# A change to a kernel

A Trainium2 kernel in Tile. Each change is traced through the code before it is run; then its result is given, and at the end why.

## The inputs

From the reference program:

~~~python
D_MODEL = 2048
BATCH = 1
SEQ = 256
DEPTH = 1
CHUNK = 64
CONV_W = 3
D_CONV = D_MODEL
N_HEADS = 16
N_KV_HEADS = 4
HEAD_DIM = 128
GROUP = N_HEADS // N_KV_HEADS
D_ATTN = N_HEADS * HEAD_DIM
D_KV = N_KV_HEADS * HEAD_DIM
IDX_HEADS = 16
IDX_DIM = 64
IDX_W_SCALE = (IDX_HEADS * IDX_DIM) ** -0.5
TOPK_MAX = 256
Q_BLOCK = 128
D_FF = 5632
ALPHA = (2.0 * DEPTH) ** 0.25
BETA = (8.0 * DEPTH) ** -0.25
LN_EPS = 1e-5
N_MOD = 6
_IN_SIZES = (D_CONV, D_CONV, D_CONV,
             D_ATTN, D_KV, D_KV,
             IDX_HEADS * IDX_DIM, IDX_DIM, IDX_HEADS,
             D_MODEL, D_MODEL)
D_IN = sum(_IN_SIZES)
kernel_name = "hybrid_shortconv_dsa_convffn_deepnorm_adaln"
_first_inputs = setup_inputs
_narrow_inputs = setup_inputs
~~~

The reference program's inputs, by name, type and shape:

~~~text
x: float32 [1, 256, 2048]
c: float32 [1, 2048]
w_cond: float32 [1, 2048, 12288]
b_cond: float32 [1, 12288]
w_in: float32 [1, 2048, 14416]
conv_a: float32 [1, 3, 2048]
idx_kn_g: float32 [1, 64]
idx_kn_b: float32 [1, 64]
w_a: float32 [1, 2048, 2048]
w_b: float32 [1, 2048, 2048]
w_o: float32 [1, 2048, 2048]
ln1_g: float32 [1, 2048]
ln1_b: float32 [1, 2048]
w_up: float32 [1, 2048, 11264]
conv_f: float32 [1, 3, 5632]
w_down: float32 [1, 5632, 2048]
ln2_g: float32 [1, 2048]
ln2_b: float32 [1, 2048]
~~~

## The kernel

This version passes the check below. Lines that stand in the diff are not repeated here, as marked.

~~~python
from contextlib import ExitStack
import numpy as np
import concourse.bass as bass
import concourse.tile as tile
from concourse import mybir
from concourse._compat import with_exitstack
from concourse.masks import make_identity
F32 = mybir.dt.float32
F32R = mybir.dt.float32r
AF = mybir.ActivationFunctionType
ALU = mybir.AluOpType
AX = mybir.AxisListType
P = 128
D = 2048
S = 256
KB = D // P
NT = S // P
G4 = 4
DFF = 5632
NFF = DFF // P
FF1 = 24
HEADS, KVH, HD = 16, 4, 128
IH, IDIM = 16, 64
TOPK = 64
CHUNK = 64
EPS = 1e-5
ALPHA = 2.0 ** 0.25
LOGIT_SCALE = HD ** -0.5
IDX_SCALE = (IH * IDIM) ** -0.5
# ... lines 30 to 37 stand in the diff
    PSUM = bass.MemoryType.PSUM
    const = ctx.enter_context(tc.tile_pool(name="const", bufs=1))
    wts = ctx.enter_context(tc.tile_pool(name="wts", bufs=1))
    acts = ctx.enter_context(tc.tile_pool(name="acts", bufs=1))
    tmp = ctx.enter_context(tc.tile_pool(name="tmp", bufs=1))
    psum = ctx.enter_context(tc.tile_pool(name="psum", bufs=1, space=PSUM))
    def row(ap, n0, n):
        return bass.AP(tensor=ap.tensor, offset=ap.offset + n0, ap=[[0, P], [1, n]])
    def act(name, dt=F32):
        return acts.tile([P, G4, S], dt, tag="act", bufs=25, name=name)
    def bank(name):
        return psum.tile([P, 512], F32, tag="mm", bufs=5, name=name)
    def abank(name):
        return psum.tile([P, 512], F32, tag="at", bufs=3, name=name)
    def raw(src, width=D):
        r = wts.tile([P, D], F32, tag="raw", bufs=4, name="raw")
        nc.sync.dma_start(r[:, :width], src)
        return r
    def unit(src, width=D):
        r = raw(src, width)
        hi = wts.tile([P, D], F32R, tag="hi", bufs=3, name="hi")
        nc.scalar.copy(hi[:, :width], r[:, :width])
        lo = wts.tile([P, D], F32R, tag="lo", bufs=3, name="lo")
        nc.vector.tensor_sub(lo[:, :width], r[:, :width], hi[:, :width].bitcast(F32))
        return hi, lo
    def split(hi, lo, x):
        nc.scalar.copy(hi, x)
        nc.vector.tensor_sub(lo, x, hi.bitcast(F32))
    class Split:
        def __init__(self, name, n=KB):
            self.name, self.hi, self.lo, self.n = name, [], [], n
        def parts(self, b):
            g, i = divmod(b, G4)
            if g == len(self.hi):
# ... lines 72 to 113 stand in the diff
    def cond(p, k):
        r = raw(t["w_cond"][p * KB + k])
        nc.vector.scalar_tensor_tensor(
            r, r, 1.0, c_b, op0=ALU.mult, op1=ALU.mult, accum_out=mod[:, p, k:k + 1])
        one = 0.0 if p in (0, 3) else 1.0
        nc.vector.tensor_scalar(
            mod[:, p, k:k + 1], mod[:, p, k:k + 1], bcond[:, p, k:k + 1], one,
            op0=ALU.add, op1=ALU.add)
    later = [(p, k) for p in (2, 3, 4, 5) for k in range(KB)]
    credit = [0.0]
    def background(rate):
        credit[0] += rate
        while credit[0] >= 1.0 and later:
# ... lines 127 to 231 stand in the diff
            per = 512 // nk
            lg = act("lg").rearrange("p a b -> p (a b)")[:, :4 * nk].rearrange("p (a b) -> p a b", a=4)
            for h0 in range(0, 4, per):
                ps = abank("lg")
                for i in range(per):
                    nc.tensor.matmul(
                        ps[:, i * nk:(i + 1) * nk], q[g][:, h0 + i, n * P:(n + 1) * P],
                        kT[:, g, :nk], start=True, stop=True)
                nc.vector.scalar_tensor_tensor(
                    lg[:, h0:h0 + per, :], ps.rearrange("p (a b) -> p a b", a=per), LOGIT_SCALE,
                    off[n][:, None, :].to_broadcast([P, per, nk]), op0=ALU.mult, op1=ALU.add)
            mx = tmp.tile([P, 4], F32, tag="mx", bufs=2, name="mx")
            nc.vector.tensor_reduce(mx, lg, axis=AX.X, op=ALU.max, negate=True)
            sm = tmp.tile([P, 4], F32, tag="sm", bufs=2, name="sm")
            for i in range(4):
                nc.scalar.activation(lg[:, i, :], lg[:, i, :], AF.Exp, bias=mx[:, i:i + 1],
                                     accum_out=sm[:, i:i + 1])
            nc.vector.reciprocal(sm, sm)
            for i in range(4):
                nc.vector.tensor_scalar_mul(lg[:, i, :], lg[:, i, :], sm[:, i:i + 1])
            po = abank("o")
            for k in range(n + 1):
                ps = abank("pT")
                for i in range(4):
                    nc.tensor.transpose(ps[:, i * P:(i + 1) * P], lg[:, i, k * P:(k + 1) * P], ident)
                pT = tmp.tile([P, 512], F32, tag="rl", bufs=3, name="pT")
                nc.scalar.copy(pT, ps)
# ... lines 259 to 362 stand in the diff
        nc.sync.dma_start(gr[:, 1, :], row(t["ln1_b"], c * 512, 512))
# ... lines 364 to 395 stand in the diff
                else:
# ... lines 397 to 410 stand in the diff
def _rows(w):
# ... lines 412 to 429 stand in the diff
        "w_b": _columns(a["w_b"][0]),
        "w_o": _rows(a["w_o"][0]),
        "ln1_cols": np.stack([a["ln1_g"][0], a["ln1_b"][0]]).reshape(2, KB, P).transpose(2, 0, 1),
        "ln1_g": a["ln1_g"][0],
        "ln1_b": a["ln1_b"][0],
        "w_up": _columns(a["w_up"][0]),
        "conv_f": a["conv_f"][0].reshape(3, NFF, P).transpose(2, 1, 0),
        "w_down": _rows(a["w_down"][0]),
        "ln2_g": a["ln2_g"][0],
        "ln2_b": a["ln2_b"][0],
    }
def build(shapes):
    import concourse.bacc as bacc
# ... lines 443 to 449 stand in the diff
    from concourse.bass_utils import run_bass_kernel_spmd
    arrays = {n: np.ascontiguousarray(v) for n, v in _layout({k: np.asarray(v) for k, v in inputs.items()}).items()}
    nc = build({n: v.shape for n, v in arrays.items()})
    r = run_bass_kernel_spmd(nc, [{f"in_{n}": v for n, v in arrays.items()}], core_ids=[0])
    return r.results[0]["out"].reshape(1, S, D)
~~~

## The check

Each version is built for the chip and then run in the instruction-level simulator with its race detector on. The run must end, and the outputs must be finite and agree with the reference within bounds. A version can fail by a data race, a semaphore race, a deadlock, NaN or inf, wrong values, a read of memory that it has not written, or a refusal by the build. The simulator fills memory that was never written with NaN and refuses most reads of bytes that still belong to an earlier tile. Tile gives a tile its slot at its first write; tiles of one tag take their slots in the order in which the code first writes them, while other ready work may be reordered; a deadlock over slots is found when the kernel is built.

## Change 1, to the kernel above

~~~diff
--- before.py
+++ after.py
@@ -30,8 +30,13 @@
 NEG = -3.0e38
 TAKEN = -3.3e38
 OFF = -1.0e37
+POOL1, POOL3, AH2, AH3, L3, L4 = 0,0,8,15,2,2
+PACE = 1,1,1,1,0
+NA = 8
+NSEG = 16
+SEGS = ((0, 2, 0, NA, 512), (2, 4, 0, NA, 512), (0, 4, NA, 16, 512), (4, 9, 0, 16, 256), (9, 16, 0, 16, 256))
 C_B, C_C, C_H, C_Q, C_K, C_V, C_QI, C_KI, C_GA, C_GB = (
-    0, 2048, 4096, 6144, 8192, 8704, 9216, 10240, 10240, 12288)
+    0, 2048, 4096, 6144, 8192, 8704, 9216, 10240, 10320, 12368)
 @with_exitstack
 def hybrid_block(ctx: ExitStack, tc: tile.TileContext, t, out):
     nc = tc.nc
@@ -72,42 +77,44 @@
                 self.hi.append(act(f"{self.name}h{g}", F32R))
                 self.lo.append(act(f"{self.name}l{g}", F32R))
             return self.hi[g][:, i, :], self.lo[g][:, i, :]
-    def wstat(ps, w, x, m=P):
-        hi, lo = w
+    def wstat(pss, ws, x, m=P):
         for k in range(KB):
             xh, xl = x.parts(k)
-            wh, wl = hi[:, k * m:(k + 1) * m], lo[:, k * m:(k + 1) * m]
-            nc.tensor.matmul(ps, wh, xh, start=k == 0, stop=False)
-            nc.tensor.matmul(ps, wh, xl, start=False, stop=False)
-            nc.tensor.matmul(ps, wl, xh, start=False, stop=k == KB - 1)
-    def xstat(ps, w, x, b0, first, last):
-        hi, lo = w
-        for i in range(G4):
-            xh, xl = x.parts(b0 + i)
-            wh, wl = hi[:, i * 512:(i + 1) * 512], lo[:, i * 512:(i + 1) * 512]
-            a, z = first and i == 0, last and i == G4 - 1
-            for n in range(NT):
-                s = slice(n * P, (n + 1) * P)
-                nc.tensor.matmul(ps[n], xh[:, s], wh, start=a, stop=False)
-                nc.tensor.matmul(ps[n], xh[:, s], wl, start=False, stop=False)
-                nc.tensor.matmul(ps[n], xl[:, s], wh, start=False, stop=z)
+            for ps, (hi, lo) in zip(pss, ws):
+                wh, wl = hi[:, k * m:(k + 1) * m], lo[:, k * m:(k + 1) * m]
+                nc.tensor.matmul(ps, wh, xh, start=k == 0, stop=False)
+                nc.tensor.matmul(ps, wh, xl, start=False, stop=False)
+                nc.tensor.matmul(ps, wl, xh, start=False, stop=k == KB - 1)
+    def xstat(ps, ws, x, b0, first, last):
+        for n in range(NT):
+            s = slice(n * P, (n + 1) * P)
+            for j, (hi, lo) in enumerate(ws):
+                for i in range(G4):
+                    xh, xl = x.parts(b0 + j * G4 + i)
+                    wh, wl = hi[:, i * 512:(i + 1) * 512], lo[:, i * 512:(i + 1) * 512]
+                    a = first and j == 0 and i == 0
+                    z = last and j == len(ws) - 1 and i == G4 - 1
+                    nc.tensor.matmul(ps[n], xh[:, s], wh, start=a, stop=False)
+                    nc.tensor.matmul(ps[n], xh[:, s], wl, start=False, stop=False)
+                    nc.tensor.matmul(ps[n], xl[:, s], wh, start=False, stop=z)
+    def groups(n, last):
+        return [(g, 1) for g in range(n)] if not last else [(g, 1) for g in range(n - 3)] + [(n - 3, 3)]
+    def row_of(cols, dst):
+        for g in range(4):
+            ps = abank("row")
+            for i in range(4):
+                k = 4 * g + i
+                nc.tensor.transpose(ps[:, i * P:(i + 1) * P], cols[:, k:k + 1].to_broadcast([P, P]), ident)
+            nc.scalar.copy(dst[g], ps)
+    c_col = const.tile([P, KB], F32)
+    nc.sync.dma_start(c_col, t["c"])
+    nc.scalar.activation(c_col, c_col, AF.Silu)
+    ident = const.tile([P, P], F32)
+    make_identity(nc, ident)
     c_b = tmp.tile([P, D], F32, tag="row", name="c_b")
-    nc.sync.dma_start(c_b, row(t["c"], 0, D))
-    nc.scalar.activation(c_b, c_b, AF.Silu)
+    row_of(c_col, [c_b[:, g * 512:(g + 1) * 512] for g in range(4)])
     bcond = const.tile([P, 6, KB], F32)
     nc.sync.dma_start(bcond, t["b_cond"])
-    ident = const.tile([P, P], F32)
-    make_identity(nc, ident)
-    conv_a = const.tile([P, KB, 3], F32)
-    nc.sync.dma_start(conv_a, t["conv_a"])
-    conv_f = const.tile([P, NFF, 3], F32)
-    nc.sync.dma_start(conv_f, t["conv_f"])
-    ln1 = const.tile([P, 2, KB], F32)
-    nc.sync.dma_start(ln1, t["ln1_cols"])
-    idx_gb = const.tile([P, 2, 2], F32)
-    nc.vector.memset(idx_gb, 0.0)
-    for j in range(2):
-        nc.sync.dma_start(idx_gb[64 * j:64 * j + 64, j, :], t["idx_gb"])
     mhalf = const.tile([P, 1], F32)
     nc.vector.memset(mhalf, -0.5)
     mod = const.tile([P, 6, KB], F32)
@@ -127,105 +134,189 @@
             credit[0] -= 1.0
             cond(*later.pop(0))
     u = Split("u")
-    for g in range(KB // G4):
-        xt = act(f"xt{g}")
-        nc.sync.dma_start(xt, t["x_t"][g])
-        for i in range(G4):
-            k = g * G4 + i
-            cond(0, k)
-            cond(1, k)
-            nc.vector.tensor_scalar(
-                xt[:, i, :], xt[:, i, :], mod[:, 1, k:k + 1], mod[:, 0, k:k + 1],
-                op0=ALU.mult, op1=ALU.add)
-            split(*u.parts(k), xt[:, i, :])
+    xt = {}
+    def modulated(k):
+        g, i = divmod(k, G4)
+        cond(0, k)
+        cond(1, k)
+        if i == 0:
+            xt[g] = act(f"xt{g}")
+            nc.sync.dma_start(xt[g], t["x_t"][g])
+        x, (hi, lo) = xt[g][:, i, :], u.parts(k)
+        nc.scalar.activation(x, x, AF.Identity, scale=mod[:, 1, k:k + 1], bias=mod[:, 0, k:k + 1])
+        nc.scalar.copy(hi, x)
+        nc.gpsimd.tensor_sub(lo, x, hi.bitcast(F32))
     def proj(c0, name):
         ps = bank(name)
-        wstat(ps[:, :S], unit(t["w_in"][c0]), u)
+        wstat([ps[:, :S]], [unit(t["w_in"][c0])], u)
         return ps
-    kw = tmp.tile([P, S], F32, tag="t1k", bufs=4, name="kw")
-    ps = bank("kw")
-    wstat(ps[:80, :S], unit(t["w_ki"], KB * 80), u, 80)
-    nc.scalar.copy(kw[:80], ps[:80, :S])
-    qi = [act(f"qi{g}") for g in range(2)]
-    for j in range(8):
-        ps = proj((C_QI) // P + j, "qi")
-        nc.scalar.copy(qi[j // 4][:, j % 4, :], ps[:, :S])
-    kT = act("kT")
-    for j in range(KVH):
-        ps = proj(C_K // P + j, "k")
-        nc.scalar.copy(kT[:, j, :], ps[:, :S])
-    q = []
-    for j in range(HEADS):
-        if j % G4 == 0:
-            q.append(act(f"q{j}"))
-        ps = proj(C_Q // P + j, "q")
-        nc.scalar.copy(q[-1][:, j % 4, :], ps[:, :S])
-        if j == 7:
-            vt = acts.tile([P, NT, 512], F32, tag="act", bufs=25, name="v")
-            pv = [bank("v0"), bank("v1")]
-            for g in range(4):
-                xstat(pv, unit(t["w_v"][g]), u, g * G4, g == 0, g == 3)
-            for n in range(NT):
-                nc.scalar.copy(vt[:, n, :], pv[n])
-    zz = tmp.tile([P, 2, P], F32, tag="t1k", bufs=4, name="zz")
-    nc.vector.memset(zz, 0.0)
-    kiT = tmp.tile([P, 2, S], F32, tag="kiT", name="kiT")
-    wi = tmp.tile([P, NT, IH], F32, tag="wi", name="wi")
+    qi, kT, q = [act(f"qi{g}") for g in range(2)], act("kT"), [act(f"q{g}") for g in range(4)]
+    vt = acts.tile([P, NT, 512], F32, tag="act", bufs=25, name="v")
+    cc, ch = [act(f"cc{g}") for g in range(4)], [act(f"ch{g}") for g in range(4)]
+    dst = qi + [kT, vt] + q + cc + ch
+    assert len(dst) == NSEG
+    def flat(x):
+        return x.rearrange("p a b -> p (a b)")
+    def seg_blocks(ps, w, k, i, n, c, first, last):
+        hi, lo = w
+        xh, xl = u.parts(k)
+        a = slice(i * n + c * P, i * n + (c + 1) * P)
+        nc.tensor.matmul(ps, hi[:, a], xh, start=first, stop=False, skip_group_check=True)
+        nc.tensor.matmul(ps, hi[:, a], xl, start=False, stop=False, skip_group_check=True)
+        nc.tensor.matmul(ps, lo[:, a], xh, start=False, stop=last, skip_group_check=True)
+    def seg_tokens(ps, w, k0, k1, n):
+        hi, lo = w
+        for m in range(NT):
+            s = slice(m * P, (m + 1) * P)
+            for k in range(k0, k1):
+                xh, xl = u.parts(k)
+                a = slice((k - k0) * n, (k - k0 + 1) * n)
+                nc.tensor.matmul(ps[m], xh[:, s], hi[:, a], start=k == k0, stop=False)
+                nc.tensor.matmul(ps[m], xh[:, s], lo[:, a], start=False, stop=False)
+                nc.tensor.matmul(ps[m], xl[:, s], hi[:, a], start=False, stop=k == k1 - 1)
+    done = [0]
+    def ahead(k):
+        while done[0] < k:
+            modulated(done[0])
+            done[0] += 1
+    def seg_unit(sg, j, w, ps):
+        k0, k1, u0, _, n = SEGS[sg]
+        if dst[u0 + j * n // 512] is vt:
+            f = [ps[0], ps[1]] if n == 512 else [ps[0][:, :256], ps[0][:, 256:]]
+            seg_tokens(f, w, k0, k1, n)
+            return
+        for c in range(n // P):
+            for k in range(k0, k1):
+                seg_blocks(ps[c // 2][:, c % 2 * S:(c % 2 + 1) * S], w, k, k - k0, n, c, k == k0, k == k1 - 1)
+    def seg_end(sg, j, ps):
+        k0, _, u0, _, n = SEGS[sg]
+        x = dst[u0 + j * n // 512]
+        for h, p in enumerate(ps):
+            if n == 256 and x is vt:
+                y, p = x[:, :, j % 2 * 256:(j % 2 + 1) * 256], p.rearrange("p (a b) -> p a b", a=2)
+            else:
+                b = h if n == 512 else j % 2
+                y = flat(x)[:, b * 512:(b + 1) * 512]
+            if k0 == 0:
+                nc.scalar.copy(y, p)
+            elif sg == 1 and (j + h) % 2 < POOL1 or sg == 3 and j % 4 < POOL3:
+                z = tmp.tile([P, 512], F32, tag="rl", bufs=3, name="part")
+                nc.scalar.copy(z, ps[h])
+                nc.gpsimd.tensor_add(y, y, z.rearrange("p (a b) -> p a b", a=2) if x is vt and n == 256 else z)
+            else:
+                nc.vector.tensor_add(y, y, p)
+    def segment(sg, to, each=None, lead=0):
+        k0, k1, u0, u1, n = SEGS[sg]
+        num = (u1 - u0) * 512 // n
+        start = max(done[0], k1)
+        if lead:
+            ws, pss = [], [[bank("s") for _ in range(n // 256)] for _ in range(lead)]
+            for k in range(k0, k1):
+                ahead(k + 1)
+                if k - k0 < lead:
+                    ws.append(unit(t[f"w_s{sg}"][k - k0], (k1 - k0) * n))
+                for j in range(lead):
+                    if j < len(ws):
+                        for kk in range(k0 if j == k - k0 else k, k + 1):
+                            for c in range(n // P):
+                                seg_blocks(pss[j][c // 2][:, c % 2 * S:(c % 2 + 1) * S], ws[j], kk, kk - k0, n, c,
+                                           kk == k0 and c % 2 == 0, kk == k1 - 1)
+        ahead(k1)
+        for j in range(num):
+            if j < lead:
+                ps = pss[j]
+            else:
+                w = unit(t[f"w_s{sg}"][j], (k1 - k0) * n)
+                ps = [bank("s") for _ in range(n // 256)]
+                seg_unit(sg, j, w, ps)
+            seg_end(sg, j, ps)
+            ahead(start + min(to - start, (to - start) * (j + 1 + PACE[sg]) // num))
+            if each:
+                each(j)
+    segment(0, 4, lead=2)
+    segment(1, 5)
+    segment(2, AH2)
+    conv_a = const.tile([P, KB, 3], F32)
+    nc.sync.dma_start(conv_a, t["conv_a"])
+    conv_f = const.tile([P, NFF, 3], F32)
+    nc.sync.dma_start(conv_f, t["conv_f"])
+    ln1 = const.tile([P, 2, KB], F32)
+    nc.sync.dma_start(ln1, t["ln1_cols"])
+    idx_gb = const.tile([P, 2, 2], F32)
+    nc.vector.memset(idx_gb, 0.0)
+    for j in range(2):
+        nc.sync.dma_start(idx_gb[64 * j:64 * j + 64, j, :], t["idx_gb"])
+    def conv3(dst, x, w):
+        nc.scalar.activation(dst, x[:, 0:S], AF.Copy, scale=w[:, 0:1])
+        for j in (1, 2):
+            nc.vector.scalar_tensor_tensor(
+                dst, x[:, j:j + S], w[:, j:j + 1], dst, op0=ALU.mult, op1=ALU.add)
+    def padded():
+        x = tmp.tile([P, S + 2], F32, tag="pad", bufs=2, name="pad")
+        nc.gpsimd.memset(x[:, 0:2], 0.0)
+        return x
+    def t1k(name):
+        return tmp.tile([P, S], F32, tag="t1k", bufs=4, name=name)
+    off = []
     def rstd(dst, var):
         nc.vector.tensor_scalar_add(dst, var, EPS)
         nc.gpsimd.tensor_tensor(dst, dst, mhalf, op=ALU.pow)
-    for n in range(NT):
-        s = slice(n * P, (n + 1) * P)
-        ps = abank("kwT")
-        nc.tensor.transpose(ps[:, :80], kw[:80, s], ident[:80, :80])
-        nc.scalar.activation(wi[:, n, :], ps[:, 64:80], AF.Copy, scale=IDX_SCALE)
-        st = tmp.tile([P, 6], F32, tag="st6", bufs=2, name="st")
-        mv = tmp.tile([P, 2], F32, tag="mv", bufs=2, name="mv")
-        rs = tmp.tile([P, 1], F32, tag="rs", bufs=2, name="rs")
-        nc.vector.bn_stats(st, ps[:, :64])
-        nc.vector.bn_aggr(mv, st)
-        rstd(rs, mv[:, 1:2])
-        for j in range(2):
-            nc.vector.tensor_scalar(
-                zz[:, j, 64 * j:64 * j + 64], ps[:, :64], mv[:, 0:1], rs,
-                op0=ALU.subtract, op1=ALU.mult)
-        pz = abank("kiT")
-        for j in range(2):
-            nc.tensor.transpose(pz[:, j * P:(j + 1) * P], zz[:, j, :], ident)
-            nc.vector.tensor_scalar(
-                kiT[:, j, s], pz[:, j * P:(j + 1) * P], idx_gb[:, j, 0:1], idx_gb[:, j, 1:2],
-                op0=ALU.mult, op1=ALU.add)
-    off = []
-    for n in range(NT):
-        nk = (n + 1) * P
-        per = 512 // nk
-        sc = tmp.tile([P, S], F32, tag="sc", bufs=2, name="sc")[:, :nk]
-        for h0 in range(0, IH, per):
-            ps = abank("dots")
-            for i in range(per):
-                h = h0 + i
-                nc.tensor.matmul(
-                    ps[:, i * nk:(i + 1) * nk], qi[h // 8][:, h // 2 % 4, n * P:(n + 1) * P],
-                    kiT[:, h % 2, :nk], start=True, stop=True)
-            rl = tmp.tile([P, 512], F32, tag="rl", bufs=3, name="rl")
-            nc.scalar.activation(rl, ps, AF.Relu)
-            for i in range(per):
-                h = h0 + i
-                r = rl[:, i * nk:(i + 1) * nk]
-                if h == 0:
-                    nc.vector.tensor_scalar_mul(sc, r, wi[:, n, 0:1])
-                else:
-                    nc.vector.scalar_tensor_tensor(
-                        sc, r, wi[:, n, h:h + 1], sc, op0=ALU.mult, op1=ALU.add)
-        nc.vector.memset(sc[:CHUNK, nk - CHUNK:], NEG)
-        m8 = tmp.tile([P, 8], F32, tag="m8", bufs=2, name="m8")
-        for _ in range(TOPK // 8):
-            nc.vector.max(m8, sc)
-            nc.vector.match_replace(sc, m8, sc, TAKEN)
-        nc.vector.tensor_scalar(sc, sc, TAKEN, OFF, op0=ALU.not_equal, op1=ALU.mult)
-        off.append(sc)
+    def indexer():
+        zz = tmp.tile([P, 2, P], F32, tag="t1k", bufs=4, name="zz")
+        nc.vector.memset(zz, 0.0)
+        kiT = tmp.tile([P, 2, S], F32, tag="kiT", name="kiT")
+        wi = tmp.tile([P, NT, IH], F32, tag="wi", name="wi")
+        for n in range(NT):
+            s = slice(n * P, (n + 1) * P)
+            ps = abank("kwT")
+            nc.tensor.transpose(ps[:, :80], kw[:80, s], ident[:80, :80])
+            nc.scalar.activation(wi[:, n, :], ps[:, 64:80], AF.Copy, scale=IDX_SCALE)
+            st = tmp.tile([P, 6], F32, tag="st6", bufs=2, name="st")
+            mv = tmp.tile([P, 2], F32, tag="mv", bufs=2, name="mv")
+            rs = tmp.tile([P, 1], F32, tag="rs", bufs=2, name="rs")
+            nc.vector.bn_stats(st, ps[:, :64])
+            nc.vector.bn_aggr(mv, st)
+            rstd(rs, mv[:, 1:2])
+            for j in range(2):
+                nc.vector.tensor_scalar(
+                    zz[:, j, 64 * j:64 * j + 64], ps[:, :64], mv[:, 0:1], rs,
+                    op0=ALU.subtract, op1=ALU.mult)
+            pz = abank("kiT")
+            for j in range(2):
+                nc.tensor.transpose(pz[:, j * P:(j + 1) * P], zz[:, j, :], ident)
+                nc.vector.tensor_scalar(
+                    kiT[:, j, s], pz[:, j * P:(j + 1) * P], idx_gb[:, j, 0:1], idx_gb[:, j, 1:2],
+                    op0=ALU.mult, op1=ALU.add)
+        for n in range(NT):
+            nk = (n + 1) * P
+            per = 512 // nk
+            sc = tmp.tile([P, S], F32, tag="sc", bufs=2, name="sc")[:, :nk]
+            for h0 in range(0, IH, per):
+                ps = abank("dots")
+                for i in range(per):
+                    h = h0 + i
+                    nc.tensor.matmul(
+                        ps[:, i * nk:(i + 1) * nk], qi[h // 8][:, h // 2 % 4, n * P:(n + 1) * P],
+                        kiT[:, h % 2, :nk], start=True, stop=True)
+                rl = tmp.tile([P, 512], F32, tag="rl", bufs=3, name="rl")
+                nc.scalar.activation(rl, ps, AF.Relu)
+                for i in range(per):
+                    h = h0 + i
+                    r = rl[:, i * nk:(i + 1) * nk]
+                    if h == 0:
+                        nc.vector.tensor_scalar_mul(sc, r, wi[:, n, 0:1])
+                    else:
+                        nc.vector.scalar_tensor_tensor(
+                            sc, r, wi[:, n, h:h + 1], sc, op0=ALU.mult, op1=ALU.add)
+            nc.vector.memset(sc[:CHUNK, nk - CHUNK:], NEG)
+            m8 = tmp.tile([P, 8], F32, tag="m8", bufs=2, name="m8")
+            for _ in range(TOPK // 8):
+                nc.vector.max(m8, sc)
+                nc.vector.match_replace(sc, m8, sc, TAKEN)
+            nc.vector.tensor_scalar(sc, sc, TAKEN, OFF, op0=ALU.not_equal, op1=ALU.mult)
+            off.append(sc)
     o = []
-    for g in range(KVH):
+    def attend(g):
         og = act(f"o{g}")
         for n in range(NT):
             nk = (n + 1) * P
@@ -259,104 +350,116 @@
                 nc.tensor.matmul(po, vt[:, k, g * P:(g + 1) * P], pT, start=k == 0, stop=k == n)
             nc.scalar.copy(og[:, :, n * P:(n + 1) * P], po.rearrange("p (a b) -> p a b", a=4))
         o.append(og)
-    def conv3(dst, x, w):
-        nc.scalar.activation(dst, x[:, 0:S], AF.Copy, scale=w[:, 0:1])
-        for j in (1, 2):
-            nc.vector.scalar_tensor_tensor(
-                dst, x[:, j:j + S], w[:, j:j + 1], dst, op0=ALU.mult, op1=ALU.add)
-    def padded():
-        x = tmp.tile([P, S + 2], F32, tag="pad", bufs=2, name="pad")
-        nc.gpsimd.memset(x[:, 0:2], 0.0)
-        return x
-    def t1k(name):
-        return tmp.tile([P, S], F32, tag="t1k", bufs=4, name=name)
+    segment(3, AH3, lead=L3)
+    kw = tmp.tile([P, S], F32, tag="t1k", bufs=4, name="kw")
+    ps = bank("kw")
+    wstat([ps[:80, :S]], [unit(t["w_ki"], KB * 80)], u, 80)
+    nc.scalar.copy(kw[:80], ps[:80, :S])
+    def meanwhile(j):
+        background(0.25)
+        if j == 7:
+            indexer()
+        if j in (11, 13, 15, 17):
+            attend((j - 11) // 2)
+        if j >= 24:
+            for b in (2 * (j - 24), 2 * (j - 24) + 1):
+                x = padded()
+                y = cc[b // 4][:, b % 4, :]
+                nc.vector.tensor_mul(x[:, 2:], y, ch[b // 4][:, b % 4, :])
+                conv3(y, x, conv_a[:, b, :])
+    segment(4, 16, meanwhile, lead=L4)
     ya = Split("ya")
     for j in range(KB):
-        pc = proj(C_C // P + j, "cc")
-        cc = t1k("cc")
-        nc.scalar.copy(cc, pc[:, :S])
-        ph = proj(C_H // P + j, "ch")
-        x = padded()
-        nc.vector.tensor_mul(x[:, 2:], cc, ph[:, :S])
-        y = t1k("y")
-        conv3(y, x, conv_a[:, j, :])
-        pb = proj(C_B // P + j, "cb")
+        y = cc[j // 4][:, j % 4, :]
+        pb = proj(j, "cb")
         nc.vector.tensor_mul(y, y, pb[:, :S])
         split(*ya.parts(j), y)
-        background(1.1)
+        background(0.75)
     ma = [act(f"ma{g}") for g in range(KB // G4)]
     for j in range(KB):
-        pg = proj(C_GA // P + j, "ga")
+        pg = proj(KB + j, "ga")
         sg = t1k("sg")
         nc.scalar.activation(sg, pg[:, :S], AF.Sigmoid)
+        background(0.42)
         pa = bank("a")
-        wstat(pa[:, :S], unit(t["w_a"][j]), ya)
+        wstat([pa[:, :S]], [unit(t["w_a"][j])], ya)
         nc.vector.tensor_mul(ma[j // 4][:, j % 4, :], sg, pa[:, :S])
-        background(1.1)
+        background(0.42)
     yb = Split("yb")
     for k in range(KB):
         split(*yb.parts(k), o[k // 4][:, k % 4, :])
     mg = Split("mg")
     for j in range(KB):
-        pg = proj(C_GB // P + j, "gb")
+        pg = proj(2 * KB + j, "gb")
         sg = t1k("sg")
         nc.scalar.activation(sg, pg[:, :S], AF.Sigmoid)
+        background(0.42)
         pb = bank("b")
-        wstat(pb[:, :S], unit(t["w_b"][j]), yb)
+        wstat([pb[:, :S]], [unit(t["w_b"][j])], yb)
         m = t1k("m")
         nc.vector.tensor_mul(m, sg, pb[:, :S])
         nc.vector.tensor_add(m, m, ma[j // 4][:, j % 4, :])
         split(*mg.parts(j), m)
-        background(2.0)
-    def row_of(p):
-        r = tmp.tile([P, D], F32, tag="row", name=f"row{p}")
-        for g in range(4):
-            ps = abank("row")
-            for i in range(4):
-                k = 4 * g + i
-                nc.tensor.transpose(ps[:, i * P:(i + 1) * P],
-                                    mod[:, p, k:k + 1].to_broadcast([P, P]), ident)
-            nc.scalar.copy(r[:, g * 512:(g + 1) * 512], ps)
-        return r
-    gm = row_of(2)
+        background(0.42)
+    gm = [flat(x)[:, h * 512:(h + 1) * 512] for x in (act("gm"), act("gm")) for h in range(2)]
+    row_of(mod[:, 2, :], gm)
     v = []
+    ab = const.tile([P, 2, KB], F32)
+    nc.vector.tensor_mul(ab[:, 0, :], ln1[:, 0, :], mod[:, 4, :])
+    nc.vector.tensor_mul(ab[:, 1, :], ln1[:, 1, :], mod[:, 4, :])
+    nc.vector.tensor_add(ab[:, 1, :], ab[:, 1, :], mod[:, 3, :])
+    u2 = Split("u2")
     st = tmp.tile([P, NT, 4, 6], F32, tag="stats", bufs=1, name="st1")
+    def moments(st, n):
+        mv = tmp.tile([P, 2], F32, tag="mv", bufs=2, name="mv")
+        rs = tmp.tile([P, 1], F32, tag="rs", bufs=2, name="rs")
+        nc.vector.bn_aggr(mv, st[:, n].rearrange("p a b -> p (a b)"))
+        rstd(rs, mv[:, 1:2])
+        off = tmp.tile([P, 1], F32, tag="nmr", bufs=2, name="nmr")
+        nc.vector.scalar_tensor_tensor(off, mv[:, 0:1], -1.0, rs, op0=ALU.mult, op1=ALU.mult)
+        return mv[:, 0:1], rs, off
+    def modulated2(n):
+        s = slice(n * P, (n + 1) * P)
+        _, rs, off = moments(st, n)
+        for g in range(KB // G4):
+            y = v[g][:, n, :]
+            nc.scalar.activation(y, y, AF.Identity, scale=rs, bias=off)
+            ps = abank("zT")
+            x = tmp.tile([P, G4, P], F32, tag="rl", bufs=3, name="u2")
+            for i in range(G4):
+                nc.tensor.transpose(ps[:, i * P:(i + 1) * P], y[:, i * P:(i + 1) * P], ident)
+            for i in range(G4):
+                k = g * G4 + i
+                if i < 3:
+                    nc.vector.tensor_scalar(
+                        x[:, i, :], ps[:, i * P:(i + 1) * P], ab[:, 0, k:k + 1], ab[:, 1, k:k + 1],
+                        op0=ALU.mult, op1=ALU.add)
+                else:
+                    nc.scalar.activation(x[:, i, :], ps[:, i * P:(i + 1) * P], AF.Identity,
+                                         scale=ab[:, 0, k:k + 1], bias=ab[:, 1, k:k + 1])
+            u2.parts(g * G4)
+            hi, lo = u2.hi[g][:, :, s], u2.lo[g][:, :, s]
+            nc.scalar.copy(hi, x)
+            eng = nc.gpsimd if n == 0 else nc.vector
+            last = eng.tensor_sub(lo, x, hi.bitcast(F32))
+        return last
     for c in range(4):
         vc = acts.tile([P, NT, 512], F32, tag="act", bufs=25, name=f"v{c}")
         xr = acts.tile([P, NT, 512], F32, tag="act", bufs=25, name=f"xr{c}")
         nc.sync.dma_start(xr, t["x"][:, :, c * 512:(c + 1) * 512])
         pm = [bank("m0"), bank("m1")]
-        for g in range(4):
-            xstat(pm, unit(t["w_o"][c * 4 + g]), mg, g * G4, g == 0, g == 3)
+        for g, m in groups(4, c == 3):
+            xstat(pm, [unit(t["w_o"][c * 4 + g + i]) for i in range(m)], mg, g * G4, g == 0, g + m == 4)
+            if c < 3:
+                background(0.6)
+        v.append(vc)
         for n in range(NT):
-            nc.vector.tensor_mul(vc[:, n, :], gm[:, c * 512:(c + 1) * 512], pm[n])
-            nc.vector.scalar_tensor_tensor(
-                vc[:, n, :], xr[:, n, :], ALPHA, vc[:, n, :], op0=ALU.mult, op1=ALU.add)
-            nc.vector.bn_stats(st[:, n, c, :], vc[:, n, :])
-        v.append(vc)
-    def norm(st, v, n):
-        mv = tmp.tile([P, 2], F32, tag="mv", bufs=2, name="mv")
-        rs = tmp.tile([P, 1], F32, tag="rs", bufs=2, name="rs")
-        nc.vector.bn_aggr(mv, st[:, n].rearrange("p a b -> p (a b)"))
-        rstd(rs, mv[:, 1:2])
-        for c in range(4):
-            nc.vector.tensor_scalar(v[c][:, n, :], v[c][:, n, :], mv[:, 0:1], rs,
-                                    op0=ALU.subtract, op1=ALU.mult)
-    for n in range(NT):
-        norm(st, v, n)
-    ab = const.tile([P, 2, KB], F32)
-    nc.vector.tensor_mul(ab[:, 0, :], ln1[:, 0, :], mod[:, 4, :])
-    nc.vector.tensor_mul(ab[:, 1, :], ln1[:, 1, :], mod[:, 4, :])
-    nc.vector.tensor_add(ab[:, 1, :], ab[:, 1, :], mod[:, 3, :])
-    u2 = Split("u2")
-    for k in range(KB):
-        ps = abank("zT")
-        for n in range(NT):
-            nc.tensor.transpose(ps[:, n * P:(n + 1) * P], v[k // 4][:, n, (k % 4) * P:(k % 4 + 1) * P], ident)
-        x = t1k("u2")
-        nc.vector.tensor_scalar(x, ps[:, :S], ab[:, 0, k:k + 1], ab[:, 1, k:k + 1],
-                                op0=ALU.mult, op1=ALU.add)
-        split(*u2.parts(k), x)
+            y = vc[:, n, :]
+            nc.vector.tensor_mul(y, gm[c], pm[n])
+            nc.vector.scalar_tensor_tensor(y, xr[:, n, :], ALPHA, y, op0=ALU.mult, op1=ALU.add)
+            nc.vector.bn_stats(st[:, n, c, :], y)
+            if c == 3:
+                last = modulated2(n)
     for c in range(4):
         gr = acts.tile([P, 2, 512], F32, tag="act", bufs=25, name="lnrow")
         nc.sync.dma_start(gr[:, 0, :], row(t["ln1_g"], c * 512, 512))
@@ -364,32 +467,46 @@
         for n in range(NT):
             nc.gpsimd.tensor_mul(v[c][:, n, :], v[c][:, n, :], gr[:, 0, :])
             nc.gpsimd.tensor_add(v[c][:, n, :], v[c][:, n, :], gr[:, 1, :])
-    gf = row_of(5)
     st2 = tmp.tile([P, NT, 4, 6], F32, tag="stats", bufs=1, name="st2")
     for half, (f0, f1) in enumerate(((0, FF1), (FF1, NFF))):
         h = Split(f"h{half}", f1 - f0)
         for f in range(f0, f1):
-            pa = bank("ha")
-            wstat(pa[:, :S], unit(t["w_up"][f]), u2)
+            pa, pg = bank("ha"), bank("hg")
+            if f == 0:
+                wstat([pa[:, :S], pg[:, :S]], [unit(t["w_up"][f]), unit(t["w_up"][NFF + f])], u2)
+            else:
+                wstat([pa[:, :S]], [unit(t["w_up"][f])], u2)
             x = padded()
             nc.scalar.copy(x[:, 2:], pa[:, :S])
             y = t1k("hy")
             conv3(y, x, conv_f[:, f, :])
             nc.scalar.activation(y, y, AF.Gelu_apprx_tanh)
-            pg = bank("hg")
-            wstat(pg[:, :S], unit(t["w_up"][NFF + f]), u2)
+            if f > 0:
+                wstat([pg[:, :S]], [unit(t["w_up"][NFF + f])], u2)
             nc.vector.tensor_mul(y, y, pg[:, :S])
             split(*h.parts(f - f0), y)
+            with tc.issue_after(last.ins):
+                background(0.75)
+        if half == 0:
+            assert not later
+            gf = tmp.tile([P, D], F32, tag="row", name="gf")
+            gf = [gf[:, g * 512:(g + 1) * 512] for g in range(4)]
+            row_of(mod[:, 5, :], gf)
+        if half == 1:
+            ln2 = []
+            for c in range(4):
+                ln2.append(acts.tile([P, 2, 512], F32, tag="act", bufs=25, name="ln2"))
+                nc.sync.dma_start(ln2[c][:, 0, :], row(t["ln2_g"], c * 512, 512))
+                nc.sync.dma_start(ln2[c][:, 1, :], row(t["ln2_b"], c * 512, 512))
         ng = (f1 - f0) // G4
         for c in range(4):
-            cs = slice(c * 512, (c + 1) * 512)
             pm = [bank("y0"), bank("y1")]
-            for g in range(ng):
-                xstat(pm, unit(t["w_down"][c * (NFF // G4) + f0 // G4 + g]), h, g * G4,
-                      g == 0, g == ng - 1)
+            for g, m in groups(ng, half == 1 and c == 3):
+                ws = [unit(t["w_down"][c * (NFF // G4) + f0 // G4 + g + i]) for i in range(m)]
+                xstat(pm, ws, h, g * G4, g == 0, g + m == ng)
             for n in range(NT):
                 y = tmp.tile([P, 512], F32, tag="rl", bufs=3, name="yd")
-                nc.vector.tensor_mul(y, gf[:, cs], pm[n])
+                nc.vector.tensor_mul(y, gf[c], pm[n])
                 if half == 0:
                     nc.vector.scalar_tensor_tensor(
                         v[c][:, n, :], v[c][:, n, :], ALPHA, y, op0=ALU.mult, op1=ALU.add)
@@ -397,14 +514,17 @@
                     nc.vector.tensor_add(v[c][:, n, :], v[c][:, n, :], y)
                     nc.vector.bn_stats(st2[:, n, c, :], v[c][:, n, :])
     for n in range(NT):
-        norm(st2, v, n)
+        mean, rs, off = moments(st2, n)
         for c in range(4):
-            gr = acts.tile([P, 2, 512], F32, tag="act", bufs=25, name="lnrow2")
-            nc.sync.dma_start(gr[:, 0, :], row(t["ln2_g"], c * 512, 512))
-            nc.sync.dma_start(gr[:, 1, :], row(t["ln2_b"], c * 512, 512))
-            nc.vector.tensor_mul(v[c][:, n, :], v[c][:, n, :], gr[:, 0, :])
-            nc.vector.tensor_add(v[c][:, n, :], v[c][:, n, :], gr[:, 1, :])
-            nc.sync.dma_start(out[n * P:(n + 1) * P, c * 512:(c + 1) * 512], v[c][:, n, :])
+            y = v[c][:, n, :]
+            if c < 2 - n:
+                nc.scalar.activation(y, y, AF.Identity, scale=rs, bias=off)
+                nc.gpsimd.tensor_mul(y, y, ln2[c][:, 0, :])
+                nc.gpsimd.tensor_add(y, y, ln2[c][:, 1, :])
+            else:
+                nc.vector.scalar_tensor_tensor(y, y, mean, ln2[c][:, 0, :], op0=ALU.subtract, op1=ALU.mult)
+                nc.vector.scalar_tensor_tensor(y, y, rs, ln2[c][:, 1, :], op0=ALU.mult, op1=ALU.add)
+            nc.sync.dma_start(out[n * P:(n + 1) * P, c * 512:(c + 1) * 512], y)
 def _columns(w):
     k, n = w.shape
     return np.ascontiguousarray(w.reshape(k // P, P, n // P, P).transpose(2, 1, 0, 3)).reshape(n // P, P, k)
@@ -412,18 +532,23 @@
     k, n = w.shape
     w = w.reshape(k // 512, 4, P, n // 512, 512).transpose(3, 0, 2, 1, 4)
     return np.ascontiguousarray(w).reshape(n // 512 * (k // 512), P, 2048)
+def _segment(w, k0, k1, u0, u1, n):
+    w = w[k0 * P:k1 * P, u0 * 512:u1 * 512].reshape(k1 - k0, P, -1, n).transpose(2, 1, 0, 3)
+    return np.ascontiguousarray(w).reshape(w.shape[0], P, (k1 - k0) * n)
 def _layout(a):
     x, w_in = a["x"][0], a["w_in"][0]
-    blocks = np.concatenate([w_in[:, :C_KI], w_in[:, C_KI + 80:]], 1)
+    whole = np.concatenate([w_in[:, :C_C], w_in[:, C_GA:]], 1)
+    seg = np.concatenate([w_in[:, a:b] for a, b in (
+        (C_QI, C_KI), (C_K, C_V), (C_V, C_QI), (C_Q, C_K), (C_C, C_Q))], 1)
     return {
         "x": x.reshape(NT, P, D).transpose(1, 0, 2),
         "x_t": x.T.reshape(KB // G4, G4, P, S).transpose(0, 2, 1, 3),
-        "c": a["c"].reshape(D),
+        "c": a["c"].reshape(KB, P).T,
         "w_cond": a["w_cond"][0].T.reshape(6 * KB, P, D),
         "b_cond": a["b_cond"][0].reshape(6, KB, P).transpose(2, 0, 1),
-        "w_in": _columns(blocks),
+        "w_in": _columns(whole),
         "w_ki": w_in[:, C_KI:C_KI + 80].reshape(KB, P, 80).transpose(1, 0, 2).reshape(P, KB * 80),
-        "w_v": _rows(w_in[:, C_V:C_QI]),
+        **{f"w_s{i}": _segment(seg, *g) for i, g in enumerate(SEGS)},
         "conv_a": a["conv_a"][0].reshape(3, KB, P).transpose(2, 1, 0),
         "idx_gb": np.stack([a["idx_kn_g"][0], a["idx_kn_b"][0]], 1),
         "w_a": _columns(a["w_a"][0]),
@@ -443,7 +568,7 @@
     nc = bacc.Bacc("TRN2", target_bir_lowering=False, num_devices=1)
     t = {n: nc.dram_tensor(f"in_{n}", list(s), F32, kind="ExternalInput").ap() for n, s in shapes.items()}
     out = nc.dram_tensor("out", [S, D], F32, kind="ExternalOutput").ap()
-    with tile.TileContext(nc) as tc:
+    with tile.TileContext(nc, schedule_with_timeline_sim=True) as tc:
         hybrid_block(tc, t, out)
     return nc
 def kernel(**inputs):
~~~

### Trace

1. The diff in order.
   - Constants: `AH2, AH3 = 8, 15`, `SEGS`, `PACE`, shifted `C_GA`, `C_GB`.
   - `wstat` and `xstat` take lists. `row_of` uses tag "at". `c_b` is now built from `c_col`.
   - `modulated(k)` and `ahead(k)` now produce `u` lazily. The projections become five `segment` calls over `qi, kT, vt, q, cc, ch` (tag "act", 25 slots) and "mm" banks.
   - `kw`, `indexer` and `attend` move around segments 3 and 4.
   - `background` rates change. `gm`, `ab`, `u2`, `modulated2`, the FFN `pa, pg` pair, `ln2` and the tail change.
   - Host layout: `_segment`, `w_s0..4`, and `w_in` without the segment columns.
   - `TileContext` gets `schedule_with_timeline_sim=True`.

2. Host layout. The segment order is QI 1024, K 512, V 512, Q 2048, C and H 4096, which is 8192 = 16 x 512 columns. `dst` has 2+1+1+4+4+4 = 16 entries in that order. `_segment` gives [unit, P, k, n], and `seg_blocks` takes `i * n + c * P`, which matches. Widths are 1024, 1024, 2048, 1280 and 1792, all within D. `C_GB` + 2048 = 14416 = D_IN. `whole` holds B, GA, GB, read as `j`, `KB + j`, `2 * KB + j`. The indices agree.

3. Do the two blocks that share a PSUM bank in the lead path clear each other? At kk = k0 only c % 2 == 0 has start, then c = 1 runs with start False. The Trainium skill's page "PSUM — Partial Sum Buffer" states that a start clears the bits of the whole bank on the quadrants written, and that a later matmul without it overwrites where the bit is clear. Block 1 therefore overwrites at kk = k0 and accumulates afterwards. In `seg_unit`, block 0 ends before block 1 starts, and `seg_tokens` likewise finishes m = 0 first. Both orders keep the sums.

4. Lead trips of segment 0: k = 0 gives unit 0, kk 0. k = 1 gives unit 0, kk 1, and unit 1, kk 0 and 1. This covers both blocks once. Two leads hold 4 of 5 "mm" banks and 2 of 3 "hi"/"lo" slots. The next unit takes the remaining weight slot, and its second bank waits for `seg_end(0)`, which needs only completed matmuls. No cycle arises there.

5. Are `cc` and `ch` complete before use? In segment 4, n = 256 and num = 32, so j // 2 indexes `dst`. `cc[0]` ends at j = 17 and `ch[0]` at j = 25. At j = 24, blocks 0 and 1 are used, which are the first half of `ch[0]`, added at `seg_end` j = 24 just before `each(24)`. At j = 31, blocks 14 and 15 use `ch[3]`'s second half, added at 31. `indexer` at 7 needs `qi` (j 0 to 3). `attend(0)` at 11 needs `kT`, `vt` and `q[0]` (j 4 to 9). `attend(3)` at 17 needs `q[3]` (14, 15). These close.

6. Who writes all sixteen blocks of `u` before each reader? `ahead(k)` runs `modulated` up to index k - 1.
   - Segment 0: start = max(0, 2) = 2. The last trip gives 2 + min(2, 2 * 9 // 8) = 4.
   - Segment 1: start 4, to 5, so done = 5.
   - Segment 2: start 5, to 8. The last trip gives 5 + min(3, 3 * 9 // 8) = 8.
   - Segment 3: k0, k1 = 4, 9, so start = max(8, 9) = 9. Its lead loop calls `ahead(5)` to `ahead(9)`. With to = 15, trip j = 0 gives 9 + min(6, 6 * 2 // 32) = 9, trip 15 gives 9 + 6 * 17 // 32 = 12, and the last gives 9 + min(6, 6 * 33 // 32) = 15.

   After segment 3, `done[0]` = 15. `modulated(0)` to `modulated(14)` have been traced and `modulated(15)` has not.

7. The next reader is `wstat([ps[:80, :S]], [unit(t["w_ki"], KB * 80)], u, 80)`. Its loop is `for k in range(KB)`. At k = 15, `x.parts(15)` has g, i = 3, 3. `self.hi` already has four entries, since k = 12 created the fourth, so no error arises in Python. It returns `hi[3][:, 3, :]` and `lo[3][:, 3, :]`. The only writers of those bytes are `nc.scalar.copy(hi, x)` and `nc.gpsimd.tensor_sub(lo, ...)` inside `modulated(15)`. That is first reached in segment 4's lead loop, at `ahead(k + 1)` with k = 15, after this `wstat`.

8. Could reordering rescue it? The matmul's read is traced first, so the later write is an overwrite after a read and must follow it. The read takes either never-written memory or bytes left by an earlier "act" tile. 24 persistent tiles plus the rotating `xt` share 25 slots, and `xt[0]`, `xt[1]` may have freed a slot that the fourth `u` tile takes. Both cases are a read of something this tile never wrote, and the result reaches `kw`, `kiT` and the top-k.

9. Pace of `background`: do the `mod` columns for `ab` exist? Credit before `ab` is 32 * 0.25 = 8, 16 * 0.75 = 12, 32 * 0.42 = 13.44 and 13.44 again, together 46.88, so 46 entries. `later` lists p = 2, 3, 4, 5, and p = 4 ends at entry 48. So `mod[:, 4, 14:16]` has no writer before `ab[:, 0, :]` reads it. The printed lines hold no memset of `mod`. This is a second unwritten read, later in the program.

10. Remaining places. `row_of(mod[:, 2, :], gm)` needs p = 2, entries 0 to 15, present. `assert not later`: 46.88 + 12 * 0.6 + 24 * 0.75 = 72.08, above 64, so it holds. `eng.tensor_sub` on GpSimd has SBUF operands only. The three-unit groups fit the three "hi" and "lo" slots. `gf[c]` is filled before the first down projection.

11. Weighing: the `kw` projection reads block 15 of `u` on every schedule, before its writer exists in the trace. The `ab` read is equally certain but comes later. NaN could be the visible symptom if the slot is fresh, yet the cause met first is the unwritten read. The forecast is a failure by reading memory not written.

Verdict before the run: it reads memory that it has not written, or goes out of bounds (chance of passing: 4 in 100).

### Result

The version read memory that it had not written, or went out of bounds.

~~~text
RuntimeError: Attempt to read data for sbuf tensor uh3_2070 (id: 203) accessed memory that's potentially conflicting with
  - xt1_666 (line 52, id: 86)
~~~

## Trying a fix

Step 7 names this fault, on step 6's count: `AH3` of 15 leaves `modulated(15)` untraced when `kw` reads block 15. `uh3_2070` is that fourth high tile, and `xt1_666` an earlier "act" tile owning the bytes. `AH3` must be 16. Step 9's `ab` needs 48 entries, so it moves behind the loop's `background` calls.

~~~diff
--- before.py
+++ after.py
@@ -31,5 +31,5 @@
 TAKEN = -3.3e38
 OFF = -1.0e37
-POOL1, POOL3, AH2, AH3, L3, L4 = 0,0,8,15,2,2
+POOL1, POOL3, AH2, AH3, L3, L4 = 0,0,8,16,2,2
 PACE = 1,1,1,1,0
 NA = 8
@@ -406,7 +406,4 @@
     v = []
     ab = const.tile([P, 2, KB], F32)
-    nc.vector.tensor_mul(ab[:, 0, :], ln1[:, 0, :], mod[:, 4, :])
-    nc.vector.tensor_mul(ab[:, 1, :], ln1[:, 1, :], mod[:, 4, :])
-    nc.vector.tensor_add(ab[:, 1, :], ab[:, 1, :], mod[:, 3, :])
     u2 = Split("u2")
     st = tmp.tile([P, NT, 4, 6], F32, tag="stats", bufs=1, name="st1")
@@ -454,4 +451,8 @@
                 background(0.6)
         v.append(vc)
+        if c == 3:
+            nc.vector.tensor_mul(ab[:, 0, :], ln1[:, 0, :], mod[:, 4, :])
+            nc.vector.tensor_mul(ab[:, 1, :], ln1[:, 1, :], mod[:, 4, :])
+            nc.vector.tensor_add(ab[:, 1, :], ab[:, 1, :], mod[:, 3, :])
         for n in range(NT):
             y = vc[:, n, :]
~~~

The last trip of segment 3 now calls `ahead` with 9 + min(7, 7 * 33 // 32) = 16, so `kw` finds all sixteen blocks written. At `c == 3` the credit is 46.88 + 7.2, which gives 54 entries against the 48 that `ab` needs, before `modulated2` reads it. No new tile is added: sixteen destinations, eight `u` tiles and one `xt` fill the 25 "act" slots. A later slot cycle or a hidden numeric fault is the remaining risk. Chance of passing: 86 in 100.

The patched version passed the check.

The pass confirms that with `AH3` = 16 every read of `u` finds its blocks written; the patched version was not run on a chip. The patch cures the fault. It traces `modulated(15)` near the end of segment 3 and not in the lead loop of segment 4, and computes `ab` later. No run tested the `ab` hunk alone, so the need for it rests on the count of 46 entries against 48. The code shows no other place to mend.

## Why change 1 failed

The rule comes from the code and the checker: bytes must be written under the tile's own name before a matmul reads them, and Tile keeps conflicting accesses in the order traced, so a later write cannot feed an earlier read. In the original kernel a full loop over `g` and `i` filled `u` before `kw`. A chip would be harmed: by the code, the sum would take stale `xt1` data for the high part of block 15, and for its low part whatever its slot held, corrupting `kw` and hence the index keys and weights (not run).

The trace in hindsight. The forecast was right. Steps 6 and 7 decided it, and both hold. The result settles the doubt in step 8, which left open never-written memory or an earlier "act" tile: the message shows the earlier tile.

The gap of step 9 recounts to 46 entries, so `mod[:, 4, 14:16]` had no writer before `ab`. The failing run stopped at `u` and did not show it. In the original kernel, rates of 1.1, 1.1 and 2.0 over 16 trips each gave 67.2, enough for all 64 entries before `ab`. In the patched version the 12 calls at 0.6 come first.

To carry over. When a producer loop is made lazy and paced by constants, compute the producer's count at each reader and compare it with the last block or column that the reader takes, also where a credit counter sets the pace.
